# A change to a kernel

A Trainium2 kernel in raw Bass. Each change is traced through the code before it is run; then its result is given, and at the end why.

## The inputs

From the reference program:

~~~python
D_MODEL = 2048
BATCH = 1
SEQ = 256
DEPTH = 1
HEAD_DIM = 128
N_HEADS_A = 8
N_HEADS_B = 8
D_A = N_HEADS_A * HEAD_DIM
D_B = N_HEADS_B * HEAD_DIM
D_MIX = D_A + D_B
IDX_HEADS = 16
IDX_DIM = 64
DSA_TOPK_MAX = 256
MOBA_BLOCK = 256
MOBA_TOPK_MAX = 3
DSA_Q_CHUNK = 64
MOBA_Q_CHUNK = 16
RMS_EPS = 1e-6
NEG_INF = -1e30
COL_WIDTHS = [D_A, D_A, D_A, D_A,
              IDX_HEADS * IDX_DIM, IDX_DIM, IDX_HEADS,
              D_B, D_B, D_B, D_B]
D_IN = sum(COL_WIDTHS)
COL_SPLITS = [int(s) for s in np.cumsum(COL_WIDTHS)[:-1]]
D_MIX_2 = D_MODEL
RWKV_HEAD = 64
RWKV_WIDTH = D_MIX_2 // 2
RWKV_HEADS = RWKV_WIDTH // RWKV_HEAD
DECAY_LORA = 64
AAA_LORA = 64
GATE_LORA = 160
GN_EPS = 64e-5
QK_NOPE = 128
QK_ROPE = 64
V_HEAD = 128
MLA_WIDTH = D_MIX_2 - RWKV_WIDTH
MLA_HEADS = MLA_WIDTH // V_HEAD
Q_LORA = 512
KV_LORA = 512
ROPE_THETA = 10000.0
Q_BLOCK = 128
D_FF = 5632
CONV_W = 3
NORM_EPS = 1e-6
NEG_INF_2 = -1e30
D_IN_2 = sum(IN_SPLITS)
def setup_inputs(seed=0):
    out = dict(first_inputs(seed))
    for name, value in second_inputs(seed + 1).items():
        if name != "x":
            out[name + "_2"] = value
    return out
def setup_inputs(seed=0):
    import zlib
    import numpy as np
    out = dict(_drawn_inputs(seed))
    spreads = {}
    factors = {'b_ada': 5.589,
     'g_norm': 4.218,
     'q_norm_a': 8.0,
     'k_norm_a': 8.0,
     'k_norm_idx': 5.782,
     'q_norm_b': 8.0,
     'k_norm_b': 8.0,
     'rwkv_w2_2': 64.0,
     'rwkv_k_k_2': 27.481,
     'rwkv_gn_w_2': 16.184,
     'rwkv_gn_b_2': 45.61,
     'mla_q_norm_g_2': 8.0,
     'mla_kv_norm_g_2': 5.574,
     'ffn_conv_b_2': 27.61,
     'rwkv_k_a_2': 5.085,
     'rwkv_r_k_2': 3.729,
     'ffn_norm_g_2': 7.636}
    for name, (base, spread) in spreads.items():
        noise = np.random.default_rng([zlib.crc32(name.encode()), seed]).standard_normal(out[name].shape)
        drawn = base * np.exp(spread * noise) if base else spread * noise
        out[name] = jnp.asarray(drawn.astype(out[name].dtype))
    for name, factor in factors.items():
        out[name] = (out[name] * factor).astype(out[name].dtype)
    return out
~~~

## The kernel

This version passes the check below. Parts that the changes do not touch are left out, as marked.

~~~python
from contextlib import ExitStack
import numpy as np
import concourse.bass as bass
from concourse import mybir
F32 = mybir.dt.float32
F32R = mybir.dt.float32r
I32 = mybir.dt.int32
ALU = mybir.AluOpType
ACT = mybir.ActivationFunctionType
AX_X = mybir.AxisListType.X
ds = bass.ds
P = 128
L = 256
TT = L // P
D = 2048
KT = D // P
DH = 128
HEADS = 8
D_A = HEADS * DH
IDX_HEADS, IDX_DIM, TOPK = 16, 64, 64
IDX_COL = 4 * D_A
KW_COL = IDX_COL + IDX_HEADS * IDX_DIM
# ... lines 23 to 27 left out
NSLOT = 4
PK = 4
PIECES = KT // PK
CH = 512
RW = 1024
NP_ = 8
N = 64
# ... lines 35 to 59 left out
        for name, rows in names:
# ... lines 61 to 63 left out
GROUP_ROWS = _place()
class Chain:
    def __init__(self, eng, sem):
        self.eng, self.sem, self.n, self.i, self.per = eng, sem, 0, None, 0
# ... lines 68 to 75 left out
    def link(self, ins):
        self.mark(ins)
        self.wait()
# ... lines 79 to 85 left out
        self.sem, self.names, self.at = sem, names, 0
# ... lines 87 to 92 left out
def build(nc, a, out):
    ctx = ExitStack()
    with ctx:
        def sb(name, *shape, dt=F32):
            return ctx.enter_context(nc.sbuf_tensor(name, [P, *shape], dt))
        def sem(name):
            return ctx.enter_context(nc.semaphore(name))
        BANK = [ctx.enter_context(nc.psum_tensor(f"bank{i}", [P, 512], F32)) for i in range(8)]
# ... lines 101 to 104 left out
        X = sb("X", 0, TT, D)
        WR = sb("WR", 4096, NSLOT, PK * CH)
        WL = sb("WL", 4096, NSLOT, PK * CH, dt=F32R)
        WH = sb("WH", 12288, 2, PK * CH, dt=F32R)
        HX = sb("HX", 16384, 2, KT, L, dt=F32R)
        HH, HL = HX[:, 0], HX[:, 1]
        YR = sb("YR", 20480, 8, L)
        cols = sb("cols", 24576, 4 * P)
        ident = sb("ident", 25088, P)
        level0T = sb("level0T", 25216, P)[:]
        small = sb("small", 25344, 512)
# ... lines 116 to 123 left out
        used = [0]
# ... lines 125 to 134 left out
        def col(name, j=0, n=1):
            g, row, _ = VEC[name]
            return cols[:, g * P + row + j:g * P + row + j + n]
        mod = small[:, 0:48]
        cs = small[:, 48:64]
        gs = small[:, 64:80]
# ... lines 141 to 159 left out
        rows = at(16384, 4, P)
# ... lines 161 to 167 left out
        KIT = at(23200, L)
# ... lines 169 to 174 left out
        mod_row = at(4096, CH)
        qsum = at(5120, 2, TT, CH)
        CA = at(4608, KT, 32)
        ada_w = [at(8192 + PK * CH * i, PK * CH) for i in range(4)]
        gate_sum = at(19200, CH)
        xT = at(0, KT, L)
        c_rows = at(16896, P)
# ... lines 182 to 188 stand in the diff
        y_bank = lambda g: BANK[1] if g < 4 else BANK[4 + g % 2]
        RKV = at(0, 24, L)
        HWA, HG0, HG1 = (at(6144 + 256 * i, L) for i in range(3))
        RAW = at(7168, 4, L + 1)
        SH = at(8196, 4, L)
        RK = at(7168, 8, L)
# ... lines 195 to 239 left out
        ST = [at(20992 + 256 * s_, 4, N) for s_ in range(2)]
# ... lines 241 to 260 left out
        AH = sb("AH", 16384, 2, PK, L, dt=F32R)
        AL = sb("AL", 18432, 2, PK, L, dt=F32R)
# ... lines 263 to 265 left out
        HX3 = sb("HX3", 27088 + 11312, 2, KT, L, dt=F32R)
        XN3 = at(16384, TT, D)
        XJ = at(2048, TT, D)
        fg_row = at(20480, D)
        rstd_row3 = at(22576, L)
# ... lines 271 to 276 stand in the diff
        x_in, params_in = sem("x_in"), sem("params_in")
        rows_clear, consts_set = sem("rows_clear"), sem("consts_set")
        pool_chain, dve_chain_s, act_chain_s = sem("pool_chain"), sem("dve_chain"), sem("act_chain")
        colsT_ready, cols_ready = sem("colsT_ready"), sem("cols_ready")
        cs_ready = sem("cs_ready")
        ada_in = [sem(f"ada_in{s}") for s in range(4)]
        ada_done = sem("ada_done")
        mod_ready, mod_cols_ready = sem("mod_ready"), sem("mod_cols_ready")
        gate_ready, gate_took = sem("gate_ready"), sem("gate_took")
        qsum_took = sem("qsum_took")
        ssq_ready, var_ready, rstd_ready, xn_ready = sem("ssq_ready"), sem("var_ready"), sem("rstd_ready"), sem("xn_ready")
        xT_ready, xT_taken = sem("xT_ready"), sem("xT_taken")
        kiT_taken, ki_ready = sem("kiT_taken"), sem("ki_ready")
# ... lines 290 to 297 left out
        row_took, bgate_in, c_in, cT_ready, x_scaled = map(sem, ["row_took", "bgate_in", "c_in", "cT_ready", "x_scaled"])
        x_updated = sem("x_updated")
        stored = sem("stored")
        hi_ready, lo_ready, ht_ready, a_ready, c_wide = map(
            sem, ["hi_ready", "lo_ready", "ht_ready", "a_ready", "c_wide"])
# ... lines 303 to 380 left out
        def attention_dve(dve, own, heads, base, bias, coef, emit, S_sb, beside=lambda h: None):
# ... lines 382 to 406 left out
        PARAMS = [(n, n) for n in VEC if not n.startswith("conv")]
        PARAM_DMAS = len(PARAMS) + 1 + 3 + 1
        def load_params(eng, names):
            for name, _ in names:
# ... lines 411 to 415 left out
                if name == "rwkv_mu_2":
                    for r0, rn, c0, w in ((0, 26, 0, P), (26, 1, 26 * P, 32)):
                        eng.dma_start(rows[row + r0:row + r0 + rn, g, 0:w],
                                      v[c0:c0 + rn * w].rearrange("(a n) -> a n", a=rn)).then_inc(params_in, 16)
                else:
                    eng.dma_start(rows[row:row + r, g, :], v.rearrange("(a n) -> a n", n=P)).then_inc(params_in, 16)
# ... lines 422 to 424 left out
        IN_PIECES = 5
        n_in = 0
        n_br = n_in + 3 * PIECES
# ... lines 428 to 439 left out
        S2, Pr2 = (WR[:, (n_wo2 + 1) % NSLOT, 768 * i:768 * (i + 1)].rearrange("p (h n) -> p h n", h=2) for i in range(2))
        def whole(n):
            return n_gate <= n < n_wo or n_low <= n < n_wo2
        C_WIDTH = (384, 384, 320)
# ... lines 444 to 451 stand in the diff
            if n_wag <= n < n_wag + PIECES:
                return 3 * P
            return CH
        def tiles_of(n):
            return PK
# ... lines 457 to 462 stand in the diff
        SPLIT = [n for n in range(n_end) if not whole(n)]
        def shared(n):
            return n >= n_dn
        def lows_before(n):
            split = [m for m in range(n) if not whole(m)]
            both = sum(shared(m) for m in split)
            return 2 * len(split) - both, both
        def low_part(eng, n, s, more, ready):
            w = (s, width_of(n), tiles_of(n))
            eng.wait_ge(hi_ready, more * 2 + (2 * nth(n) + s + 1))
            eng.tensor_tensor(half(WL, n % NSLOT, *w), half(WR, n % NSLOT, *w), half(WH, nth(n) % 2, *w),
                              ALU.subtract).then_inc(ready, 1)
# ... lines 475 to 490 left out
        def view(tensor, at_slot, width, k=PK):
            return tensor[:, at_slot, :].rearrange("p (k n) -> p k n", k=k)[:, :, 0:width]
        def half(tensor, at_slot, s, width, k):
            return view(tensor, at_slot, width, k)[:, s * k // 2:(s + 1) * k // 2, :]
        @block.sync
        def _(sp):
            def load(n, src, width, k=PK, shift=0):
                if n >= NSLOT or not isinstance(shift, int):
                    sp.wait_ge(piece_done, shift + (n - NSLOT + 1))
                sp.dma_start(view(WR, n % NSLOT, width, k), src).then_inc(piece_in[n % NSLOT], 16)
            def chunk(n, w, c0, width, shift=0):
                for q in range(PIECES):
                    src = w[q * PK * P:(q + 1) * PK * P, ds(c0, width)]
                    load(n + q, src.rearrange("(k p) n -> p k n", p=P), width, shift=shift)
            w_ada, w_in, w_out = a["w_ada"][0], a["w_in"][0], a["w_out"][0]
            def ada_row(n, k, c0):
# ... lines 507 to 526 stand in the diff
                g, row, r = VEC[f"conv{tap}"]
# ... lines 528 to 543 stand in the diff
                chunk(n_br + 8 * PIECES, w_in, B_COL + j * CH, CH, shift=j * PIECES)
            for k in range(KT):
                ada_row(n_gate + k, k, 2 * D)
            with sp.Fori(0, 4) as i:
# ... lines 548 to 550 left out
            for j in range(3):
                chunk(n_c + PIECES * j, w_in2, CQ_COL + sum(C_WIDTH[:j]), C_WIDTH[j])
            with sp.Fori(0, 6) as i:
                chunk(n_rkv, w_in2, i * CH, CH, shift=i * PIECES)
            def low_rank(n, name, p0, r0, r):
                sp.wait_ge(piece_done, n - NSLOT + 1)
                sp.dma_start(WR[p0:p0 + r, n % NSLOT, 0:RW], a[name][0, r0:r0 + r, :]).then_inc(piece_in[n % NSLOT], 16)
# ... lines 558 to 564 left out
            for m, (c, q) in enumerate(WO2_ORDER):
                if m == 1:
                    sp.wait_ge(probsT_ready, 3 * HEADS)
                elif m == 3:
                    sp.wait_ge(y_sum, 1)
                src = a["w_out_2"][0][q * PK * P:(q + 1) * PK * P, c * CH:(c + 1) * CH]
# ... lines 571 to 575 left out
            with sp.Fori(0, FT // PK) as i:
                for c in range(4):
                    src = wd[ds(i * (PK * P), PK * P), c * CH:(c + 1) * CH]
                    load(n_dn + c, src.rearrange("(k p) n -> p k n", p=P), CH, shift=i * PIECES)
            for s in range(2):
                for t in range(TT):
                    sp.wait_ge(fin_ready, TT * s + t + 1)
                    o = slice(s * D // 2, (s + 1) * D // 2)
                    sp.dma_start(out[0, t * P:(t + 1) * P, o], XN3[:, t, o]).then_inc(stored, 16)
            sp.wait_ge(stored, 16 * 2 * TT)
        @block.gpsimd
        def _(pool):
# ... lines 588 to 630 left out
            R_, K_, V_ = RKV[:, 0:8], RKV[:, 8:16], RKV[:, 16:24]
# ... lines 632 to 646 left out
            for f in range(8):
                ins = pool.tensor_scalar(RK[:, f, :], RK[:, f, :], col("rwkv_r_k_2", f), None, ALU.mult)
# ... lines 649 to 712 left out
        def _(pe):
            def highs(n, s, more=0):
                pe.wait_ge(hi_ready, more * 2 + (2 * nth(n) + s + 1))
            def split(n, k, more=0, pk=PK):
                by_pool, by_dve = lows_before(n)
                if k == pk // 2 and shared(n):
                    pe.wait_ge(lo_ready_dve, more + (by_dve + 1))
                elif k % (pk // 2) == 0:
                    pe.wait_ge(lo_ready, more * (1 if shared(n) else 2) + (by_pool + k // (pk // 2) + 1))
# ... lines 722 to 728 left out
            def product(out, stat, mov, start, stop):
                pe.matmul(out, stat[0], mov[0], start=start, stop=False, skip_group_check=True)
                pe.matmul(out, stat[0], mov[1], start=False, stop=False, skip_group_check=True)
                return pe.matmul(out, stat[1], mov[0], start=False, stop=stop, skip_group_check=True)
            def high_product(out, hx, kk, t, w, start):
                o = slice(t * P, (t + 1) * P)
                pe.matmul(out, hx[:, 0, kk, o], w, start=start, stop=False, skip_group_check=True)
                return pe.matmul(out, hx[:, 1, kk, o], w, start=False, stop=False, skip_group_check=True)
            def low_product(out, hx, kk, t, w, stop):
                return pe.matmul(out, hx[:, 0, kk, t * P:(t + 1) * P], w, start=False, stop=stop, skip_group_check=True)
            def used(s, last):
                last.then_inc(half_done if s == 0 else piece_done, 1)
            def tok_chunk(n, pair, width, more=0, begin=lambda kk: None, hx=HX):
                for q in range(PIECES):
                    wh, wl = view(WH, nth(n + q) % 2, width), view(WL, (n + q) % NSLOT, width)
# ... lines 744 to 758 left out
            def feat_chunk(n, pair, width, more=0, begin=lambda kk: None, pk=PK):
                for q in range(KT // pk):
                    wh, wl = view(WH, nth(n + q) % 2, width, pk), view(WL, (n + q) % NSLOT, width, pk)
# ... lines 762 to 771 left out
            def wide_chunk(n, first, width, more=0, begin=lambda kk: None, hx=HX):
                for q in range(PIECES):
                    wh, wl = view(WH, nth(n + q) % 2, width), view(WL, (n + q) % NSLOT, width)
                    for s in range(2):
# ... lines 776 to 785 left out
                        split(n + q, ks[0], more)
                        for k in ks:
                            kk = q * PK + k
                            for f in range(width // P):
                                last = pe.matmul(BANK[(first + f) % 8][:, 0:L], wl[:, k, f * P:(f + 1) * P], hx[:, 0, kk, :],
                                                 start=False, stop=kk == KT - 1, skip_group_check=True)
                        used(s, last)
            def ada_piece(n, k, bank):
                arrived(n)
                for g in range(4):
                    o = slice(32 * g, 32 * g + 32)
                    last = pe.matmul(bank[o, :], CW[:, k, :], WR[:, n % NSLOT, g * CH:(g + 1) * CH], start=k == 0,
# ... lines 798 to 843 stand in the diff
                    pe.wait_ge(xT_taken, 2 * (base + g - 1))
                for f in range(2):
                    for t in range(TT):
                        o = bank[:, f * L + t * P:f * L + (t + 1) * P]
                        x = src[:, t, (2 * g + f) * P:(2 * g + f + 1) * P]
                        last = (pe.matmul(o, x, diag[:, t, :], start=True, stop=True) if scaled else
                                pe.transpose(o, x, ident[:]))
                last.then_inc(xT_ready, 1)
            def all_to_feature(src, kt, first, base):
                for g in range(kt // 2):
                    to_feature(src, g, first, base)
            def taken(ht, *turn):
                def begin(kk):
                    if kk % 2 == 0:
                        if turn and kk // 2 + 2 < 8:
                            turn[0](kk // 2 + 2)
                        pe.wait_ge(ht_ready, ht + kk // 2 + 1)
                return begin
            pe.wait_ge(consts_set, 1)
            pe.wait_ge(c_in, 16)
            pe.transpose(BANK[7][:, 0:KT], c_rows[0:KT, :], ident[0:KT, 0:KT]).then_inc(cT_ready, 1)
            pe.wait_ge(c_wide, 1)
# ... lines 866 to 901 stand in the diff
                for t in range(TT):
                    last = pe.transpose(BANK[4][:, lo * L + t * P:lo * L + (t + 1) * P], KIX[:, t, lo, :], ident[:])
            last.then_inc(kixT_ready, 1)
# ... lines 905 to 934 left out
            for b in range(2):
                for j in range(8):
                    if b == 0 and j < 2:
                        continue
                    pe.wait_ge(act_took, 4 if b == 0 and j == 2 else b * 16 + 6 + 2 * j - 2)
# ... lines 940 to 948 left out
            pe.wait_ge(act_took, ACT_RKV)
            def turn_y(g):
                if g < 4:
                    pe.wait_ge(out_taken, 4 * (g + 1))
                    if g:
                        pe.wait_ge(ht_ready, 8 + g)
                else:
                    if g == 4:
                        pe.wait_ge(out_taken, 4 * HEADS)
                    pe.wait_ge(ht_ready, 8 + g - 1)
# ... lines 959 to 972 left out
            def gate_chunk(g):
                o = slice(32 * g, 32 * g + 1)
# ... lines 975 to 981 stand in the diff
                if kk == 10:
                    gate_chunk(0)
                    gate_chunk(1)
                if kk % 2 == 0:
                    pe.wait_ge(ht_ready, 8 + max(kk // 2 + 1, 4))
# ... lines 987 to 989 left out
            def row_of(bank, q):
                pe.wait_ge(xn_ready, 2 * (q + 1))
# ... lines 992 to 1008 left out
            def last_turns(base, updated, ht):
                def begin(kk):
                    if kk in (4, 6):
                        turn_x(6 + (kk == 6), base, updated)
                    if kk % 2 == 0:
                        pe.wait_ge(ht_ready, ht + kk // 2 + 1)
# ... lines 1015 to 1018 left out
            pe.wait_ge(xT_taken, 2 * 24)
            for j in range(3):
                if j == 2:
                    pe.wait_ge(act_took, ACT_RKV + 2)
# ... lines 1023 to 1049 left out
            for g in range(4):
                if g == 2:
                    pe.wait_ge(xT_taken, 2 * 29)
                for f in range(2):
                    for q in range(2):
                        rows_ = slice(64 * q, 64 * q + 64)
# ... lines 1056 to 1063 left out
            for part, (n, stride) in enumerate(((n_uq, 192), (n_uq + 2, 192), (n_ukv, 256), (n_ukv + 2, 256))):
                c0 = 0 if part < 2 else 4
# ... lines 1066 to 1085 left out
                width = stride - P
# ... lines 1087 to 1250 left out
            def out2_piece(m, begin=lambda kk: None):
                c, q = WO2_ORDER[m]
                n = n_wo2 + m
                wh, wl = view(WH, nth(n) % 2, CH), view(WL, n % NSLOT, CH)
# ... lines 1255 to 1306 left out
            def down(g, first, final, more=0):
                pe.wait_ge(a_ready, more + (g + 1))
                for c in range(4):
# ... lines 1310 to 1312 left out
                    wh, wl = view(WH, nth(n) % 2, CH), view(WL, n % NSLOT, CH)
# ... lines 1314 to 1336 left out
        def _(act):
            own = Chain(act, act_chain_s)
            act.dma_start(c_rows[0:KT, :], a["c"][0].rearrange("(a n) -> a n", n=P)).then_inc(c_in, 16)
            for t in range(TT):
                act.dma_start(X[:, t, :], a["x"][0, t * P:(t + 1) * P, :]).then_inc(x_in, 16)
            def high(n, more=0, first=lambda s: None):
                for s in range(2):
# ... lines 1344 to 1349 stand in the diff
                        else:
                            act.wait_ge(piece_done, more + (SPLIT[nth(n) - 2] + 1))
                    w = (s, width_of(n + more if isinstance(more, int) else n), tiles_of(n))
                    act.activation(half(WH, nth(n) % 2, *w), half(WR, n % NSLOT, *w), ACT.Copy).then_inc(hi_ready, 1)
            def rest_then_next(n, more=0, following=True, rest=True):
                for q in (2, 3, 4, 5)[0 if rest else 2:4 if following else 2]:
                    high(n + q, more)
            def sqrt_of(dst, src):
                return act.activation(dst, src, ACT.Sqrt)
            def read_chunk(n, pair, dsts, func=ACT.Copy, more=0, width=CH, parts=P):
                act.wait_ge(piece_done, more + (n + PIECES))
                for t, dst in enumerate(dsts):
                    act.activation(dst, BANK[2 * pair + t][0:parts, 0:width], func).then_inc(act_took, 1)
            act.wait_ge(cT_ready, 1)
            act.activation(cs, BANK[7][:, 0:KT], ACT.Silu).then_inc(cs_ready, 1)
# ... lines 1365 to 1367 left out
            for t in range(TT):
                act.activation(XN[t], X[:, t, :], ACT.Square, accum_out=ss[:, t:t + 1]).then_inc(ssq_ready, 1)
            act.wait_ge(var_ready, 1)
# ... lines 1371 to 1379 stand in the diff
                    act.wait_ge(xT_ready, base + g + 1)
                    for f in range(2):
                        k = 2 * g + f
                        act.activation(dsts[k], BANK[first + (base + g) % 2][:, f * L:(f + 1) * L], ACT.Copy,
                                       scale=gains[k] if gains else 1.0).then_inc(xT_taken, 1)
            def take_one(hf, g, base, ht, gains):
                act.wait_ge(xT_ready, base + g + 1)
                if g >= 2:
                    act.wait_ge(ht_ready, ht + g - 1)
                for f in range(2):
                    act.activation(hf[:, g % 2, f, :], BANK[4 + (base + g) % 2][:, f * L:(f + 1) * L], ACT.Copy,
                                   scale=gains[2 * g + f]).then_inc(xT_taken, 1)
            def take_split(hf, groups, base, ht, n, gains=None, biases=None):
                for g in range(groups):
                    if g == 6:
                        high(n + 2)
                    act.wait_ge(xT_ready, base + g + 1)
                    if g >= 2:
                        act.wait_ge(ht_ready, ht + g - 1)
                    for f in range(2):
                        k = 2 * g + f
                        src = BANK[4 + (base + g) % 2][:, f * L:(f + 1) * L]
                        if biases:
                            ins = act.activation(hf[:, g % 2, f, :], src, ACT.Identity, bias=biases[k], scale=gains[k])
                        else:
# ... lines 1405 to 1433 stand in the diff
            def head_root(b, j):
                act.wait_ge(head_var, b * 4 + j)
                hr = hrstd[:, 8 * ((j - 1) % 2):8 * ((j - 1) % 2) + 8]
# ... lines 1437 to 1443 left out
                                   BANK[4 + 2 * (c % 2) + g][:, :], ACT.Copy,
                                   scale=qgain[:, ds(b + (0 if c < 2 else 2), 1)]).then_inc(headT_taken, 1)
            act.wait_ge(ki_ready, 1)
# ... lines 1447 to 1453 stand in the diff
            high(n_br + 2 * PIECES)
            take_stage(1)
            head_root(0, 1)
            high(n_br + 2 * PIECES + 1)
# ... lines 1458 to 1467 left out
            for b in range(2):
                more = b * (8 * PIECES)
                for j in range(8):
                    if b == 0 and j < 2:
                        continue
                    n, pair = n_br + PIECES * j, j % 2
# ... lines 1474 to 1496 left out
            act.wait_ge(piece_done, n_gate)
# ... lines 1498 to 1547 left out
            for j in range(3):
                rest_then_next(n_c + PIECES * j)
                act.wait_ge(piece_done, n_c + PIECES * (j + 1))
                for t in range(TT):
                    for (b0, b1), which, (c0, c1) in C_PARTS[j]:
                        dst = KPE[:, t, :] if which == 2 else CQ[:, 2 * which + t, c0:c1]
                        ins = act.activation(dst, BANK[2 * (2, 1, 2)[j] + t][:, b0:b1], ACT.Copy, scale=rstd[:, t:t + 1])
# ... lines 1555 to 1639 left out
            def take_state(m, c):
                for s in range(2):
                    name, c0 = ("P1", "U", "Y")[m - 1], (0, 4 * N, 0)[m - 1]
# ... lines 1643 to 1713 left out
        def _(dve):
# ... lines 1715 to 1718 left out
            def norm_dve(q):
# ... lines 1720 to 1724 left out
                inverse_mean(rstd, ss, D).then_inc(var_ready, 1)
            def make_diag(q):
                dve.wait_ge(rstd_ready, q + 1)
                for t in range(TT):
                    dve.tensor_scalar(diag[:, t, :], ident[:], rstd[:, t:t + 1], None, ALU.mult).then_inc(xn_ready, 1)
            def split_one(hf, g, base, first, hx=HX):
                k = slice(first + 2 * g, first + 2 * g + 2)
                dve.wait_ge(xT_taken, 2 * (base + g + 1))
                own.link(dve.tensor_copy(hx[:, 0, k, :], hf[:, g % 2]))
                dve.tensor_tensor(hx[:, 1, k, :], hf[:, g % 2], hx[:, 0, k, :], ALU.subtract).then_inc(ht_ready, 1)
            def ht_split(hf, groups, base, first):
                for g in range(groups):
                    split_one(hf, g, base, first)
            def spread_c(dst):
                dve.tensor_copy(dst, cs.unsqueeze(2).to_broadcast([P, KT, 32])).then_inc(c_wide, 1)
# ... lines 1740 to 1782 stand in the diff
                own.link(dve.tensor_reduce(kss[:, t:t + 1], square[:, t, 0:IDX_DIM], AX_X, ALU.add))
            inverse_mean(krstd, kss, IDX_DIM).then_inc(ki_var, 1)
            dve.wait_ge(ki_rstd, 1)
# ... lines 1786 to 1791 left out
            def choose_keys():
                for s in range(16):
# ... lines 1794 to 1797 left out
                    for f in range(2):
# ... lines 1799 to 1802 left out
                        else:
                            ins = dve.scalar_tensor_tensor(out=sc, in0=r, scalar=wt, in1=sc, op0=ALU.mult, op1=ALU.add)
                            if f == 1:
                                ins.then_inc(relu_used, 1)
# ... lines 1807 to 1820 left out
                for t, (c0, w) in enumerate(halves):
# ... lines 1822 to 1833 left out
                    own.link(dve.tensor_tensor(gt, gt, causal_dist[:, c0:c0 + w], ALU.add))
            for b in range(2):
                for j in range(4):
                    s = stage[:, j % 2]
                    flat = s.rearrange("p t n -> p (t n)")
# ... lines 1839 to 1845 stand in the diff
                    own.link(dve.tensor_reduce(hs, sq.rearrange("p (g n) -> p g n", n=DH), AX_X, ALU.add))
                    inverse_mean(hr, hs, DH).then_inc(head_var, 1)
                    dve.wait_ge(head_rstd, b * 4 + j + 1)
# ... lines 1849 to 1854 left out
            dve.wait_ge(piece_done, n_gate)
# ... lines 1856 to 1860 left out
            def split_y(g):
                k = slice(2 * g, 2 * g + 2)
                dve.wait_ge(xT_taken, 2 * (8 + g + 1))
                dve.tensor_tensor(HL[:, k, :], y_bank(g)[:, :].rearrange("p (k n) -> p k n", k=2), HH[:, k, :],
                                  ALU.subtract).then_inc(ht_ready, 1)
# ... lines 1866 to 1880 left out
            for c in range(4):
# ... lines 1882 to 1884 left out
                dve.wait_ge(piece_done, n_wo + PIECES * (c + 1))
# ... lines 1886 to 1981 left out
            R_, K_, V_ = RKV[:, 0:8], RKV[:, 8:16], RKV[:, 16:24]
# ... lines 1983 to 1985 left out
            for f in range(8):
                ins = dve.tensor_scalar(KKn[:, f, :], K_[:, f, :], col("rwkv_k_k_2", f), None, ALU.mult)
# ... lines 1988 to 2212 left out
~~~

## The check

Each version is built for the chip and then run in the instruction-level simulator with its race detector on. The run must end, and the outputs must be finite and agree with the reference within bounds. A version can fail by a data race, a semaphore race, a deadlock, NaN or inf, wrong values, a read of memory that it has not written, or a refusal by the build. The simulator fills memory that was never written with NaN and refuses most reads of bytes that still belong to an earlier tile.

## Change 1, to the kernel above

~~~diff
--- before.py
+++ after.py
@@ -182,7 +182,7 @@
         gate_row = at(22016, D)
         CW = at(24224, KT, 32)
         group_col = ident[:].rearrange("p (g m) -> p g m", m=32)[:, :, 0]
-        half_col = small[:, 400:402]
+        all_col = small[:, 400:402]
         ones = level0T
         wo_tmp = at(10752, 2, CH)
         Y_TURNS = (7, 9, 11, 13)
@@ -271,6 +271,7 @@
         hf4 = at(0, 2, 2, L)
         piece_in = [sem(f"piece_in{s}") for s in range(NSLOT)]
         piece_done = sem("piece_done")
+        second_in = [sem(f"second_in{s}") for s in range(NSLOT)]
         lo_ready_dve = sem("lo_ready_dve")
         half_done = sem("half_done")
         act_took, dve_took = sem("act_took"), sem("dve_took")
@@ -444,8 +445,17 @@
         C_PARTS = [[((0, 384), 0, (0, 384))],
                    [((0, 128), 0, (384, 512)), ((128, 384), 1, (0, 256))],
                    [((0, 256), 1, (256, 512)), ((256, 320), 2, (0, 64))]]
+        KEY_PIECE = 2
+        def pair_at(e, c):
+            return n_in + IN_PIECES * (e // 2) + (e % 2) * (KEY_PIECE + 1) + c
+        def key_at(q):
+            return n_in + IN_PIECES * q + KEY_PIECE
+        def is_pair(n):
+            return n_in <= n < n_in + 4 * IN_PIECES and n % IN_PIECES != KEY_PIECE
+        def pairs_in_slot(n):
+            return sum(m % NSLOT == n % NSLOT and is_pair(m) for m in range(n + 1))
         def width_of(n):
-            if n_in <= n < n_in + 4 * IN_PIECES and n % IN_PIECES == 0:
+            if n_in <= n < n_br and n % IN_PIECES == KEY_PIECE:
                 return P
             if n_c <= n < n_rkv:
                 return C_WIDTH[(n - n_c) // PIECES]
@@ -457,6 +467,7 @@
         def nth(n):
             return n - sum(whole(m) for m in range(n))
         n_end = n_dn + 4 * (FT // PK)
+        TURN_BANK = (4, 5, 6, 7, 1, 4, 5, 6)
         WO2_ORDER = [(c, q) for c in (0, 1, 2) for q in (2, 3)] + [(c, q) for c in (0, 1, 2) for q in (0, 1)] + [
             (3, q) for q in (2, 3, 0, 1)]
         WO2_END = (8, 10, 12, 16)
@@ -507,20 +518,27 @@
                 if n >= NSLOT:
                     sp.wait_ge(piece_done, n - NSLOT + 1)
                 sp.dma_start(WR[:, n % NSLOT, :], w_ada[k * P:(k + 1) * P, c0:c0 + D]).then_inc(piece_in[n % NSLOT], 16)
-            w_mod = w_ada[:, 0:2 * D].rearrange("(i k p) (h c n) -> i c p k h n", k=2, p=P, h=2, c=4)
-            def ada_quarter(m, first, end):
+            w_mod = w_ada[:, 0:2 * D].rearrange("(i k p) (h e n) -> i e h p k n", k=PK, p=P, h=2, e=8)
+            def ada_eighth(e, first=0, end=4):
                 for i in range(first, end):
-                    n = 8 * m + i
+                    n = 4 * e + i
                     if n >= 4:
                         sp.wait_ge(ada_done, n - 3)
-                    for k in range(2):
-                        sp.dma_start(ada_w[n % 4][:, k * 2 * CH:(k + 1) * 2 * CH].rearrange("p (h n) -> p h n", h=2),
-                                     w_mod[i, m, :, k]).then_inc(ada_in[n % 4], 16)
-            def in_piece(q, i):
-                c0, width = ((KW_COL, P), (0, CH), (IDX_COL, CH), (CH, CH), (IDX_COL + CH, CH))[i]
-                src = w_in[q * PK * P:(q + 1) * PK * P, c0:c0 + width]
-                load(n_in + IN_PIECES * q + i, src.rearrange("(k p) n -> p k n", p=P), width)
-            ada_quarter(0, 0, 4)
+                    for h in range(2):
+                        sp.dma_start(ada_w[n % 4][:, h * 2 * CH:(h + 1) * 2 * CH].rearrange("p (k n) -> p k n", k=PK),
+                                     w_mod[i, e, h]).then_inc(ada_in[n % 4], 16)
+            def pair_piece(e, c):
+                n = pair_at(e, c)
+                if n >= NSLOT:
+                    sp.wait_ge(piece_done, n - NSLOT + 1)
+                rows_ = w_in[2 * e * P:2 * (e + 1) * P, :]
+                for s, c0 in enumerate((c * CH, IDX_COL + c * CH)):
+                    sp.dma_start(half(WR, n % NSLOT, s, CH, PK),
+                                 rows_[:, c0:c0 + CH].rearrange("(k p) n -> p k n", p=P)) \
+                        .then_inc((piece_in, second_in)[s][n % NSLOT], 16)
+            def key_piece(q):
+                load(key_at(q), w_in[q * PK * P:(q + 1) * PK * P, KW_COL:KW_COL + P].rearrange("(k p) n -> p k n", p=P), P)
+            ada_eighth(0, 0, 2)
             sp.wait_ge(rows_clear, 1)
             load_params(sp, PARAMS[18:])
             for tap in range(3):
@@ -528,16 +546,14 @@
                 sp.dma_start(rows[row:row + r, g, :],
                               a["ffn_conv_w_2"][0, tap, :].rearrange("(a n) -> a n", n=P)).then_inc(params_in, 16)
             sp.dma_start(kin_g, a["k_norm_idx"][0:1, :].to_broadcast([P, IDX_DIM])).then_inc(params_in, 16)
-            ada_quarter(0, 4, 8)
-            for q in range(4):
-                in_piece(q, 0)
-                in_piece(q, 1)
-                for i, (first, end) in enumerate(((0, 3), (3, 4), (4, 6))):
-                    if q < 3:
-                        ada_quarter(q + 1, first, end)
-                    in_piece(q, 2 + i)
-                if q < 3:
-                    ada_quarter(q + 1, 6, 8)
+            ada_eighth(0, 2, 4)
+            for e in range(8):
+                pair_piece(e, 0)
+                pair_piece(e, 1)
+                if e % 2 == 0:
+                    key_piece(e // 2)
+                if e < 7:
+                    ada_eighth(e + 1)
             with sp.Fori(2, 8) as j:
                 chunk(n_br, w_in, j * CH, CH, shift=j * PIECES)
             with sp.Fori(0, 8) as j:
@@ -798,46 +814,68 @@
                                      stop=k == KT - 1)
                 last.then_inc(piece_done, 1)
             def mod_piece(n):
-                i = n % 8
-                pe.wait_ge(ada_in[n % 4], 32 * (n // 4 + 1))
-                if i == 0 and n >= 8:
-                    pe.wait_ge(mod_ready, n // 8)
-                for g in range(4):
+                e, i = n // 4, n % 4
+                pe.wait_ge(ada_in[n % 4], 32 * (e + 1))
+                if i == 0 and e:
+                    pe.wait_ge(mod_ready, e)
+                w = ada_w[n % 4].rearrange("p (h k n) -> p h k n", h=2, k=PK)
+                for g in range(PK):
                     o = slice(32 * g, 32 * g + 32)
-                    last = pe.matmul(BANK[0][o, :], CA[:, 2 * i + g // 2, :], ada_w[n % 4][:, g * CH:(g + 1) * CH],
-                                     start=i == 0, stop=i == 7)
+                    last = pe.matmul(BANK[0][o, :].rearrange("p (h n) -> p h n", h=2), CA[:, PK * i + g, :], w[:, :, g, :],
+                                     start=i == 0, stop=i == 3)
                 last.then_inc(ada_done, 1)
             def mod_cols(m):
                 pe.wait_ge(row_took, m + 1)
                 for j in range(4):
-                    last = pe.matmul(BANK[0][:, 2 * j:2 * j + 2], mod_row[:, j * P:(j + 1) * P], half_col,
+                    last = pe.matmul(BANK[0][:, 2 * j:2 * j + 2], mod_row[:, j * P:(j + 1) * P], all_col,
                                      start=True, stop=True)
                 last.then_inc(mod_cols_ready, 1)
-            def piece(n, q, token, first, width):
-                if token:
-                    i = (n - n_in) % IN_PIECES
-                    if q == 3 and i == 3:
-                        pe.wait_ge(act_took, 4)
-                    elif q or i == 3:
-                        pe.wait_ge(qsum_took, 4 * q + (2 if i == 3 else 0))
-                wh, wl = view(WH, nth(n) % 2, width), view(WL, n % NSLOT, width)
+            def key_keys(q):
+                n = key_at(q)
+                wh, wl = view(WH, nth(n) % 2, P), view(WL, n % NSLOT, P)
                 for k in range(PK):
                     kk = q * PK + k
                     if kk % 2 == 0:
                         pe.wait_ge(ht_ready, kk // 2 + 1)
                     split(n, k)
-                    if token:
-                        for t in range(TT):
-                            o = slice(t * P, (t + 1) * P)
-                            last = product(BANK[first + t][:, 0:width], (HH[:, kk, o], HL[:, kk, o]),
-                                           (wh[:, k, :], wl[:, k, :]), k == 0, k == PK - 1)
-                    else:
-                        for f in range(width // P):
-                            o = slice(f * P, (f + 1) * P)
-                            last = product(BANK[first + f // 2][:, (f % 2) * L:(f % 2 + 1) * L],
-                                           (wh[:, k, o], wl[:, k, o]), (HH[:, kk, :], HL[:, kk, :]),
-                                           kk == 0 and f % 2 == 0, kk == KT - 1)
+                    last = product(BANK[1][:, 0:L], (wh[:, k, :], wl[:, k, :]), (HH[:, kk, :], HL[:, kk, :]),
+                                   kk == 0, kk == KT - 1)
                     done(k, last)
+            def pair(e, c, between=lambda: None):
+                n = pair_at(e, c)
+                wh, wl = view(WH, nth(n) % 2, CH), view(WL, n % NSLOT, CH)
+                if e == 7 and c:
+                    pe.wait_ge(act_took, 4)
+                elif e or c:
+                    pe.wait_ge(qsum_took, 4 * e + 2 * c)
+                pe.wait_ge(ht_ready, e + 1)
+                highs(n, 0)
+                for k in range(2):
+                    for t in range(TT):
+                        last = high_product(BANK[2 + t][:, :], HX, 2 * e + k, t, wh[:, k, :], k == 0)
+                between()
+                split(n, 0)
+                for k in range(2):
+                    for t in range(TT):
+                        last = low_product(BANK[2 + t][:, :], HX, 2 * e + k, t, wl[:, k, :], k == 1)
+                used(0, last)
+                if e == 0:
+                    pe.wait_ge(xT_taken, 2 * (7, 8)[c])
+                highs(n, 1)
+                feature = lambda f: BANK[4 + 2 * c + f // 2][:, (f % 2) * L:(f % 2 + 1) * L]
+                for k in range(2):
+                    kk = 2 * e + k
+                    for f in range(4):
+                        w = wh[:, 2 + k, f * P:(f + 1) * P]
+                        pe.matmul(feature(f), w, HH[:, kk, :], start=kk == 0 and f % 2 == 0, stop=False, skip_group_check=True)
+                        pe.matmul(feature(f), w, HL[:, kk, :], start=False, stop=False, skip_group_check=True)
+                split(n, PK // 2)
+                for k in range(2):
+                    kk = 2 * e + k
+                    for f in range(4):
+                        last = pe.matmul(feature(f), wl[:, 2 + k, f * P:(f + 1) * P], HH[:, kk, :], start=False,
+                                         stop=kk == KT - 1, skip_group_check=True)
+                used(1, last)
             def to_feature(src, g, first, base, scaled=False):
                 bank = BANK[first + (base + g) % 2]
                 if base + g >= 2:
@@ -866,36 +904,37 @@
             for n in range(4):
                 mod_piece(n)
             def turn_in(g):
-                pe.wait_ge(xn_ready, 2)
-                if g >= 2:
-                    pe.wait_ge(xT_taken, 2 * (g - 1))
+                if g >= 5:
+                    pe.wait_ge(xT_taken, 2 * (g - 4))
                 for f in range(2):
                     for t in range(TT):
-                        last = pe.transpose(BANK[4 + g % 2][:, f * L + t * P:f * L + (t + 1) * P],
+                        last = pe.transpose(BANK[TURN_BANK[g]][:, f * L + t * P:f * L + (t + 1) * P],
                                             XN[t][:, (2 * g + f) * P:(2 * g + f + 1) * P], ident[:])
                 last.then_inc(xT_ready, 1)
-            for n in range(4, 8):
-                turn_in(2 * (n - 4))
-                turn_in(2 * (n - 4) + 1)
-                if n == 7:
-                    pe.wait_ge(params_in, PARAM_DMAS * 16)
-                    for g, r in enumerate(GROUP_ROWS):
-                        last = pe.transpose(BANK[6][:, g * P:g * P + r], rows[0:r, g, :], ident[0:r, 0:r])
-                    last.then_inc(colsT_ready, 1)
-                mod_piece(n)
-            for q in range(4):
-                more = 8 * (q + 1)
-                mod_cols(q)
-                for i, (token, first, width) in enumerate(((False, 1, P), (True, 2, CH), (False, 4, CH), (True, 2, CH), (False, 6, CH))):
-                    if q < 3:
-                        for n in range(*((0, 3), (3, 4), (4, 5), (5, 6), (6, 8))[i]):
-                            mod_piece(more + n)
-                    piece(n_in + IN_PIECES * q + i, q, token, first, width)
-                    if q == 3 and i == 1:
-                        pe.wait_ge(kiT_taken, 1)
-                        for t in range(TT):
-                            last = pe.transpose(BANK[0][:, t * P:t * P + P], KIT[:, t * P:(t + 1) * P], ident[:])
-                        last.then_inc(ki_ready, 1)
+            pe.wait_ge(xn_ready, 2)
+            turn_in(0)
+            turn_in(1)
+            pe.wait_ge(params_in, PARAM_DMAS * 16)
+            for g, r in enumerate(GROUP_ROWS):
+                last = pe.transpose(BANK[3][:, g * P:g * P + r], rows[0:r, g, :], ident[0:r, 0:r])
+            last.then_inc(colsT_ready, 1)
+            mod_cols(0)
+            for g in range(2, 8):
+                turn_in(g)
+            for e in range(8):
+                if e % 2:
+                    key_keys(e // 2)
+                pair(e, 0)
+                if e < 7:
+                    for n in range(4):
+                        mod_piece(4 * (e + 1) + n)
+                    pair(e, 1, lambda: mod_cols(e + 1))
+                else:
+                    pe.wait_ge(kiT_taken, 1)
+                    for t in range(TT):
+                        last = pe.transpose(BANK[0][:, t * P:t * P + P], KIT[:, t * P:(t + 1) * P], ident[:])
+                    last.then_inc(ki_ready, 1)
+                    pair(e, 1)
             pe.wait_ge(act_took, 6)
             pe.wait_ge(kix_ready, 4)
             for lo in range(2):
@@ -975,7 +1014,7 @@
                 if g >= 2:
                     pe.wait_ge(gate_took, g - 1)
                 pe.matmul(BANK[6 + g % 2][:, :], ones[o, :], gate_sum[o, :], start=True, stop=True).then_inc(gate_ready, 1)
-            pe.wait_ge(row_took, 5)
+            pe.wait_ge(row_took, 9)
             def y_turned(kk):
                 if kk in (2, 4, 6, 8):
                     turn_y(kk // 2 + 3)
@@ -1344,6 +1383,8 @@
                     first(s)
                     if s == 0:
                         act.wait_ge(piece_in[n % NSLOT], more * (16 // NSLOT) + 16 * (n // NSLOT + 1))
+                    elif is_pair(n):
+                        act.wait_ge(second_in[n % NSLOT], 16 * pairs_in_slot(n))
                     if nth(n) >= 2 or not isinstance(more, int):
                         if s == 0:
                             act.wait_ge(half_done, more + (nth(n) - 1))
@@ -1371,9 +1412,9 @@
             sqrt_of(rstd, rstd).then_inc(rstd_ready, 1)
             act.wait_ge(rstd_ready, 1)
             act.activation(XN[1], X[:, 1, :], ACT.Copy, scale=rstd[:, 1:2]).then_inc(xn_ready, 1)
-            for g in range(8):
+            def take_in(g):
                 act.wait_ge(xT_ready, g + 1)
-                act.activation(xT[:, 2 * g:2 * g + 2, :].rearrange("p f n -> p (f n)"), BANK[4 + g % 2][:, :],
+                act.activation(xT[:, 2 * g:2 * g + 2, :].rearrange("p f n -> p (f n)"), BANK[TURN_BANK[g]][:, :],
                                ACT.Copy).then_inc(xT_taken, 2)
             def take_feature(dsts, base, gains=None, first=4):
                 for g in range(len(dsts) // 2):
@@ -1405,29 +1446,33 @@
                             ins = act.activation(hf[:, g % 2, f, :], src, ACT.Copy, scale=gains[k] if gains else 1.0)
                         ins.then_inc(xT_taken, 1)
                 high(n + 3)
-            for q in range(4):
-                act.wait_ge(ada_done, 8 * (q + 1))
+            for e in range(8):
+                act.wait_ge(ada_done, 4 * (e + 1))
                 act.activation(mod_row, BANK[0][:, :], ACT.Copy).then_inc(row_took, 1)
-                n = n_in + IN_PIECES * q
-                high(n)
-                act.wait_ge(mod_ready, q + 1)
-                for k in range(4 * q, 4 * q + 4):
+                if e == 0:
+                    take_in(0)
+                    take_in(1)
+                act.wait_ge(mod_ready, e + 1)
+                act.wait_ge(xT_taken, 4 if e == 0 else 16)
+                for k in range(2 * e, 2 * e + 2):
                     act.activation(xT[:, k, :], xT[:, k, :], ACT.Identity, bias=mod[:, k:k + 1],
                                    scale=gs[:, k:k + 1]).then_inc(x_scaled, 1)
-                high(n + 1)
-                if q == 3:
-                    act.wait_ge(piece_done, n + 1)
+                high(pair_at(e, 0))
+                if e == 0:
+                    for g in range(2, 8):
+                        take_in(g)
+                if e == 7:
+                    act.wait_ge(piece_done, key_at(3) + 1)
                     act.activation(KIT, BANK[1][:, 0:L], ACT.Copy).then_inc(kiT_taken, 1)
-                high(n + 2)
-                high(n + 3)
-                if q < 3:
-                    high(n + 4)
+                high(pair_at(e, 1))
+                if e % 2 == 0:
+                    high(key_at(e // 2))
             def take_stage(i):
-                act.wait_ge(piece_done, n_in + 3 * IN_PIECES + 2 * i + 2)
+                act.wait_ge(half_done, nth(pair_at(7, i)) + 1)
                 for t in range(TT):
                     act.activation(stage[:, i, t, :], BANK[2 + t][:, :], ACT.Copy).then_inc(act_took, 1)
             def take_queries(j):
-                act.wait_ge(piece_done, n_in + 3 * IN_PIECES + 2 * j + 3)
+                act.wait_ge(piece_done, pair_at(7, j) + 1)
                 for t in range(TT):
                     act.activation(QI[:, 4 * j + 2 * t:4 * j + 2 * t + 2, :].rearrange("p a n -> p (a n)"),
                                    BANK[4 + 2 * j + t][:, :], ACT.Copy).then_inc(act_took, 1)
@@ -1447,7 +1492,6 @@
             for t in range(TT):
                 act.activation(KI[:, t, :], BANK[0][:, t * P:t * P + KW], ACT.Copy).then_inc(act_took, 1)
             take_stage(0)
-            high(n_in + 4 * IN_PIECES - 1)
             take_queries(0)
             act.wait_ge(ki_var, 1)
             sqrt_of(krstd, krstd).then_inc(ki_rstd, 1)
@@ -1740,43 +1784,50 @@
             dve.wait_ge(consts_set, 1)
             dve.wait_ge(cs_ready, 1)
             spread_c(CA)
-            own.link(dve.tensor_tensor(half_col, group_col[:, 0:2], group_col[:, 2:4], ALU.add))
+            own.link(dve.tensor_reduce(all_col[:, 0:1], group_col, AX_X, ALU.add))
+            own.link(dve.tensor_copy(all_col[:, 1:2], all_col[:, 0:1]))
             norm_dve(0)
             dve.wait_ge(rstd_ready, 1)
             dve.tensor_scalar(XN[0], X[:, 0, :], rstd[:, 0:1], None, ALU.mult).then_inc(xn_ready, 1)
             dve.wait_ge(colsT_ready, 1)
             for g, r in enumerate(GROUP_ROWS):
-                last = dve.tensor_copy(cols[:, g * P:g * P + r], BANK[6][:, g * P:g * P + r])
+                last = dve.tensor_copy(cols[:, g * P:g * P + r], BANK[3][:, g * P:g * P + r])
             last.then_inc(cols_ready, 1)
             dve.wait_ge(cols_ready, 1)
+            two_rows = lambda v: v.rearrange("p (h k) -> p h k", h=2)
+            def columns(e):
+                o = slice(2 * e, 2 * e + 2)
+                dve.wait_ge(mod_cols_ready, e + 1)
+                own.link(dve.tensor_tensor(two_rows(mod[:, 0:2 * KT])[:, :, o],
+                                           BANK[0][:, 0:8].rearrange("p (h j two) -> p h j two", h=2, two=2)[:, :, :, 0],
+                                           two_rows(col("b_ada", 0, 2 * KT))[:, :, o], ALU.add))
+                dve.scalar_tensor_tensor(out=gs[:, o], in0=mod[:, KT + 2 * e:KT + 2 * e + 2], scalar=1.0,
+                                         in1=col("g_norm", 2 * e, 2), op0=ALU.add, op1=ALU.mult).then_inc(mod_ready, 1)
+            def scaled_split(g):
+                k = slice(2 * g, 2 * g + 2)
+                dve.wait_ge(x_scaled, 2 * (g + 1))
+                own.link(dve.tensor_copy(HH[:, k, :], xT[:, k, :]))
+                dve.tensor_tensor(HL[:, k, :], xT[:, k, :], HH[:, k, :], ALU.subtract).then_inc(ht_ready, 1)
+            def sum_up(e, c):
+                dve.wait_ge(half_done, nth(pair_at(e, c)) + 1)
+                if e:
+                    dve.wait_ge(qsum_took, 4 * (e - 1) + 2 * c + 2)
+                for t in range(TT):
+                    if e == 0:
+                        ins = dve.tensor_copy(qsum[:, c, t, :], BANK[2 + t][:, :])
+                    else:
+                        ins = dve.tensor_tensor(qsum[:, c, t, :], qsum[:, c, t, :], BANK[2 + t][:, :], ALU.add)
+                    ins.then_inc(qsum_took, 1)
+            columns(0)
             for b in range(2):
                 own.mark(dve.tensor_scalar(qgain[:, b:b + 1], col(("q_norm_a", "q_norm_b")[b]), float(DH) ** -0.5, None, ALU.mult))
                 own.mark(dve.tensor_copy(qgain[:, 2 + b:3 + b], col(("k_norm_a", "k_norm_b")[b])))
-            two_rows = lambda v: v.rearrange("p (h k) -> p h k", h=2)
-            for q in range(4):
-                o = slice(4 * q, 4 * q + 4)
-                dve.wait_ge(mod_cols_ready, q + 1)
-                own.link(dve.tensor_tensor(two_rows(mod[:, 0:2 * KT])[:, :, o],
-                                           BANK[0][:, 0:8].rearrange("p (j h) -> p h j", h=2),
-                                           two_rows(col("b_ada", 0, 2 * KT))[:, :, o], ALU.add))
-                dve.scalar_tensor_tensor(out=gs[:, o], in0=mod[:, KT + 4 * q:KT + 4 * q + 4], scalar=1.0,
-                                         in1=col("g_norm", 4 * q, 4), op0=ALU.add, op1=ALU.mult).then_inc(mod_ready, 1)
-                for g in (2 * q, 2 * q + 1):
-                    k = slice(2 * g, 2 * g + 2)
-                    dve.wait_ge(x_scaled, 2 * (g + 1))
-                    own.link(dve.tensor_copy(HH[:, k, :], xT[:, k, :]))
-                    dve.tensor_tensor(HL[:, k, :], xT[:, k, :], HH[:, k, :], ALU.subtract).then_inc(ht_ready, 1)
-                if q < 3:
-                    if q:
-                        dve.wait_ge(qsum_took, 4 * q)
-                    for i in range(2):
-                        dve.wait_ge(piece_done, n_in + IN_PIECES * q + 2 * i + 2)
-                        for t in range(TT):
-                            if q == 0:
-                                ins = dve.tensor_copy(qsum[:, i, t, :], BANK[2 + t][:, :])
-                            else:
-                                ins = dve.tensor_tensor(qsum[:, i, t, :], qsum[:, i, t, :], BANK[2 + t][:, :], ALU.add)
-                            ins.then_inc(qsum_took, 1)
+            scaled_split(0)
+            for e in range(7):
+                sum_up(e, 0)
+                columns(e + 1)
+                sum_up(e, 1)
+                scaled_split(e + 1)
             dve.wait_ge(act_took, 2)
             for t in range(TT):
                 own.link(dve.tensor_tensor(square[:, t, 0:IDX_DIM], KI[:, t, 0:IDX_DIM], KI[:, t, 0:IDX_DIM], ALU.mult))
@@ -1839,7 +1890,7 @@
                     sq = square.rearrange("p t n -> p (t n)")
                     dve.wait_ge(act_took, 4 * (j + 1) if b == 0 and j < 2 else b * 16 + 6 + 2 * (j + 1))
                     if b == 0 and j < 2:
-                        dve.wait_ge(qsum_took, 12)
+                        dve.wait_ge(qsum_took, 28)
                         own.link(dve.tensor_tensor(flat, flat, qsum[:, j].rearrange("p t n -> p (t n)"), ALU.add))
                     own.link(dve.tensor_tensor(sq, flat, flat, ALU.mult))
                     hs, hr = hss[:, 8 * (j % 2):8 * (j % 2) + 8], hrstd[:, 8 * (j % 2):8 * (j % 2) + 8]
~~~

### Trace

1. Hunks, in order.
- `half_col` becomes `all_col`, same two columns of `small`. `second_in[4]` is new.
- `pair_at`, `key_at`, `is_pair`, `pairs_in_slot` renumber pieces 0..19; `width_of` takes a new bound. `TURN_BANK` is new.
- SP: `ada_eighth`, `pair_piece`, `key_piece` replace the quarters.
- PE: `mod_piece` (bank 0), `mod_cols`, `key_keys` (bank 1), `pair` (banks 2, 3 and 4..7), `turn_in` on banks 4,5,6,7,1,4,5,6, parameter transposes on bank 3; `row_took` 9.
- ACT: `second_in` wait, `take_in`, eight trips, `take_stage` on `half_done`, one `high` moved.
- DVE: `all_col`, `columns`, `scaled_split`, `sum_up`; `qsum_took` 28.

2. Numbering. `pair_at` gives 0,1 | 3,4 | 5,6 | 8,9 | 10,11 | 13,14 | 15,16 | 18,19; keys are 2,7,12,17. SP issues in that order. ACT runs `high` on 0,1,2,3,4,5,6,7,…,18,19, and PE consumes the same sequence (`key_keys(e // 2)` opens odd trips). The cumulative `hi_ready` and `lo_ready` counts therefore still name the right piece. The pool's loop is left out; it has no hunk.

3. Does `n_in <= n < n_br` cover all keys? `n_br = n_in + 3 * PIECES` is 12, so keys 12 and 17 get width 512 while the DMA fills 128 columns of each 512-wide row. `high` and `low_part` then also process columns 128..511 of slots 0 and 1. Those bytes were written by full-width pieces 8 and 13 (perhaps since overwritten by their finite low parts), and the slot's new DMA waited for `piece_done` 9 and 14. `key_keys` views width `P`, so the surplus never reaches a product. The target WH half is guarded by `half_done` and `piece_done` of piece n-2. This costs time, not correctness.

4. Do the two DMAs of a pair have separate completion? Half 0 raises `piece_in`, half 1 raises `second_in`. `high` at s=1 waits `16 * pairs_in_slot(n)`. For n=4 (slot 0) pairs 0 and 4 give 32; for n=18 (slot 2) pairs 6, 10, 14, 18 give 64, with key 2 excluded. Key pieces raise only `piece_in`, so its 16*(n//4+1) count still holds. Reuse of a slot waits `piece_done` n-3, so no two loads share a count in flight.

5. Ada shapes. Columns 4096 split as h2, e8, n256; each `w_mod[i, e, h]` is [128,4,256] into 1024 columns. Two DMAs give 32, and PE waits 32*(e+1). Buffer reuse waits `ada_done` n-3. Row block 4i+g matches `CA[:, PK * i + g, :]`. Output [32,2,256] is one full bank per quadrant, and the moving view is [128,2,256]. The four quadrants are separate zero regions, so each group's `start=i == 0` leaves the others alone, as the Trainium skill's PSUM page states for bank times quadrant.

6. Column recovery. Each quadrant now holds a partial sum for the same columns. `all_col` is 1 at partitions 0, 32, 64, 96, so the matmul adds all four. Output column 2j, with j = 2h + local, is read by "(h j two)" at `two`=0 and lands at `mod` h*16+2e+local. That matches column h*2048+e*256+local*128, and `gs` reads `KT + 2 * e`. Is `all_col` ready? DVE links both writes before the `XN[0]` increment, and PE waits `xn_ready` 2 before `mod_cols(0)`.

7. Bank 0 cycle. ACT copies after `ada_done` 4(e+1); `mod_cols` waits `row_took`; DVE reads after `mod_cols_ready`; the next `mod_piece` with i=0 waits `mod_ready` e. Overwriting `mod_row` needs the next `ada_done`, which follows `mod_cols` in PE's program order. The last reuse, the key transpose, follows `pair(7, 0)`, which waited `ht_ready` 8, itself after `columns(7)`.

8. Turn banks. g=5,6,7 reuse banks 4,5,6 and wait 2,4,6, meaning groups 0,1,2 are taken. Bank 7 held `c`; `c_wide` follows `cs_ready`. Bank 3's parameters are copied before `cols_ready`, and the first bank 3 product waits `ht_ready` 1. Feature products of trip 0 wait 14 for banks 4,5 and 16 for 6,7. Bank 1 is written on trip 1, after 16.

9. Transposes 2..7 now run after `mod_cols(0)`, so DVE may write `HH` and ACT may write `WH` while PE still reads `XN`. Would those alias? The placement of `XN` is left out; no printed line puts it there, so this stays open.

10. `pair` arithmetic. Rows 2e..2e+1, halves k=0,1 token and k=2,3 feature. Token groups open with k==0 in banks 2,3, and the low products close them. Feature f=0 clears its bank at kk=0; f=1 finds clear bits and overwrites, then accumulates. High×high, high×low and low×high terms are all present, matching `product`. `split(n, 0)` and `split(n, 2)` ask for the first and second low halves.

11. Sums. `pair(e, c)` waits `qsum_took` 4e+2c, except `pair(0, 0)`, which waits neither count, and `pair(7, 1)`, which waits `act_took` 4. DVE supplies 2 per `sum_up`, released by `half_done`; the read-modify-write waits 4(e-1)+2c+2, its own earlier store. Total 7*4 = 28 matches the later wait.

12. Deadlock, trip 0 to 1. ACT takes groups 0,1, awaits `mod_ready` 1 (PE reaches `mod_cols(0)` with no further ACT need), scales, runs `high(0)`, then takes 2..7, which PE transposes before `pair(0, 0)`. ACT's `high(2)` needs `half_done` 1 and `piece_done` 1, both from `pair(0, 0)`. Its `row_took` 2 follows, and PE's `between` in `pair(0, 1)` meets it; DVE has by then done `sum_up(0, 0)` and runs `columns(1)`. Middle: `ada_eighth(5)` follows key 12, needing `piece_done` 9, which PE meets through `pair(3, 0)`; it is consumed after piece 10. No cycle.

13. Last trip. ACT waits `piece_done` 18, copies `KIT`, runs `high(19)` (`half_done` 18, `piece_done` 18), then `KI` (2), stage 0 (4) on `half_done` 19, queries 0 (6) on `piece_done` 19. PE's `pair(7, 1)` waits 4, so stage 0 has left banks 2,3. Stage 1 waits `half_done` 20 and queries 1 wait 20. The removed `high` is the one now run earlier. `row_took` is 8 plus one, agreeing with 9.

14. No fault is established; the odd width bound in step 3 is harmless. The riskiest new access is the feature product on banks still being emptied, closed by `pe.wait_ge(xT_taken, 2 * (7, 8)[c])`. The remaining doubt is the unseen home of `XN`. The forecast is a pass.

Verdict before the run: it passes the check (chance of passing: 77 in 100).

### Result

The version read memory that it had not written, or went out of bounds.

~~~text
RuntimeError: Attempt to read data for sbuf tensor WR_50 (id: 8) accessed memory that's potentially conflicting with
  - WL_51 (line 104, 
~~~

## Trying a fix

The message refuses a read of `WR` on bytes that still belong to `WL`; it is cut after `line 104`, which stands with `WL_51`. Both tensors are placed at 4096. With `n_br` at 12, `n_in <= n < n_br` gives keys 2 and 7 width `P`, but keys 12 and 17 width `CH`. `key_piece` loads only 128 columns of each row. Columns 128 to 511 of slot 0 were last written through `WL`, as the low parts of piece 8, so `high(12)` reads them as `WR` without a new load. Key 17 repeats this in slot 1 after piece 13. Step 3 saw the surplus but called it harmless. The changed condition in `width_of` must cover all twenty pieces. Mending it there corrects `high` and `low_part` together; loading 512 columns would only move unused data.

~~~diff
--- before.py
+++ after.py
@@ -456,5 +456,5 @@
             return sum(m % NSLOT == n % NSLOT and is_pair(m) for m in range(n + 1))
         def width_of(n):
-            if n_in <= n < n_br and n % IN_PIECES == KEY_PIECE:
+            if n_in <= n < n_in + 4 * IN_PIECES and n % IN_PIECES == KEY_PIECE:
                 return P
             if n_c <= n < n_rkv:
~~~

Keys 2, 7, 12 and 17 now have width 128 in the load, the high copy, the low part and the product, so no stale `WL` column is read. The first piece of the later chunks is 20, outside the bound, and no semaphore count changes. A fault hidden behind piece 12 remains possible, in the last trip or through the unseen placement of `XN`. The printed counts for trips 4 to 7 agree, which makes a pass likely. Chance of passing: 88 in 100.

The patched version passed the check.

The run confirms the bound as the cause and shows no second fault behind piece 12; the patched version was not run on a chip. The patch cures the fault: `high` and `low_part` no longer touch the columns that `key_piece` leaves unloaded. It adds no wait and gives up no overlap and no part of the change. That `high(12)` is the refused read follows from the code, since the message names tensors and no instruction.

## Why change 1 failed

The rule that decides the case comes from the stated check: most reads of bytes that still belong to an earlier tile are refused, even when nothing uses the value. `low_part` overwrites the raw weight in place under the other name. Where the rest of a slot was last written that way, a piece may therefore be read through `WR` only as wide as its own load.

Before the change the test in `width_of` ran to `n_in + 4 * IN_PIECES`, so every key piece had the width of its load.

On a chip the surplus is finite leftovers: `key_keys` views only width `P`, and later pieces rewrite those columns. By the printed code only the checker objects (not run).

The trace in hindsight. Step 3 went wrong. It found the exact bound, the pieces, the slots and the surplus columns, and even noted that the bytes were "perhaps since overwritten by their finite low parts". It then closed with "This costs time, not correctness", testing whether a product uses the values and not whether the check allows the read.

The "perhaps" was a certainty: PE needs the low parts of pair 8 before it raises `piece_done` 9, and the load of piece 12 waits for exactly that.

Step 14 repeated the error as "the odd width bound in step 3 is harmless". The numbers in step 3 recount correctly, and its claim that no product takes the surplus holds. Step 9 left the home of `XN` open; the patched version passed the check without a change there.

To carry over. When pieces are renumbered over slots with two aliased names, evaluate each width predicate for every piece and compare the columns read with the columns the load writes. Most surplus reads fail this check if those bytes were last written under the other name, even when nothing uses the result.
